# A change to a kernel

A Trainium2 kernel in raw Bass. Each change is traced through the code before it is run; then its result is given, and at the end why.

## The inputs

From the reference program:

~~~python
D_MODEL = 1024
BATCH = 1
SEQ = 256
DEPTH = 1
CHUNK = 64
EPS = 1e-6
GLA_HEADS = 4
GLA_DK = 128
GLA_DV = 128
GLA_LOWRANK = 16
GLA_TAU = 16.0
GLA_QK = GLA_HEADS * GLA_DK
GLA_V = GLA_HEADS * GLA_DV
SGU_GROUPS = 4
SGU_GROUP_DIM = 128
SGU_BLOCK = 128
SGU_W = SGU_GROUPS * SGU_GROUP_DIM
PEER_HEADS = 8
PEER_DKEY = 256
PEER_NKEYS = 128
PEER_TOPK = 16
PEER_EXPERTS = PEER_NKEYS * PEER_NKEYS
PEER_TOKEN_BLOCK = 128
IN_COLS = (GLA_QK, GLA_QK, GLA_V, GLA_V, GLA_LOWRANK, SGU_W, SGU_W, D_MODEL, D_MODEL)
IN_WIDTH = sum(IN_COLS)
GRID_W = 64
CTX_LEN = 256
RET_HEADS = 4
RET_DK = 256
RET_DV = 512
RET_CHUNK = 128
FOURIER_GROUPS = 4
FOURIER_DG = 256
D_FF = 2816
ROPE_BASE = 10000.0
N_MOD = 9
RET_QK = RET_HEADS * RET_DK
RET_V = RET_HEADS * RET_DV
FOURIER_W = FOURIER_GROUPS * FOURIER_DG
IN_COLS_2 = 2 * RET_QK + 2 * RET_V + FOURIER_W + 2 * D_MODEL
_drawn_inputs = setup_inputs
def setup_inputs(seed=0):
    out = dict(first_inputs(seed))
    for name, value in second_inputs(seed + 1).items():
        if name != "x":
            out[name + "_2"] = value
    return out
def setup_inputs(seed=0):
    import zlib
    import numpy as np
    out = dict(_drawn_inputs(seed))
    spreads = {}
    factors = {'gla_norm_g': 3.865,
     'sgu_ln_g': 6.014,
     'sgu_ln_b': 6.093,
     'sgu_b': 3.85,
     'final_g': 2.771,
     'c_ctx_2': 3.789,
     'b_ada_2': 3.154,
     'norm_ffn1_2': 8.0,
     'norm_mix_2': 8.0,
     'ret_gn_w_2': 25.823,
     'norm_ffn2_2': 31.095,
     'norm_final_2': 8.103}
    for name, (base, spread) in spreads.items():
        noise = np.random.default_rng([zlib.crc32(name.encode()), seed]).standard_normal(out[name].shape)
        drawn = base * np.exp(spread * noise) if base else spread * noise
        out[name] = __import__('jax').numpy.asarray(drawn.astype(out[name].dtype))
    for name, factor in factors.items():
        out[name] = (out[name] * factor).astype(out[name].dtype)
    return out
~~~

## The kernel

This version passes the check below. Parts that the changes do not touch are left out, as marked.

~~~python
import concourse.bass as bass
from concourse import mybir
from contextlib import ExitStack
F32 = mybir.dt.float32
F32R = mybir.dt.float32r
U32 = mybir.dt.uint32
ACT = mybir.ActivationFunctionType
ALU = mybir.AluOpType
AXX = mybir.AxisListType.X
P = 128
D = 1024
KB = D // P
T = 256
TT = T // P
EPS = 1e-6
HEADS = 4
CHUNK = 64
NCK = T // CHUNK
TAU = 16.0
PEER_HEADS, TOPK, NKEYS = 8, 16, 128
SLOTS = PEER_HEADS * TOPK
NEG = -3.0e38
FF = 2816 // P
RH, RV = 4, 512
N_MOD = 9
MODB = N_MOD * KB
PRE = 32
PRE_ROW = NKEYS - PRE
NE = NKEYS - PRE
UNITS = T // 8
ADA_UNITS = UNITS - 2
ORDER = [
# ... lines 33 to 53 left out
NCH = _n
COLS = {}
# ... lines 56 to 60 left out
NCOLS = _n
N_GLA, N_PEER, N_CTX1, N_FINAL, N_FFN1, N_MIX, N_CTXMIX, N_FFN2, N_LAST = range(9)
SPLIT_NORM = {n: i for i, n in enumerate((N_GLA, N_PEER, N_CTX1, N_FFN1, N_MIX, N_CTXMIX, N_FFN2))}
NORM_BANK = (4, 4, 3, 4, 4, 0, 4, 4, 0)
CTX_E = NE - 10
def ada_through(n):
    return min(MODB, (n + 1) * MODB // ADA_UNITS)
def at(first, step, it):
    return first if it is None else it * step + first
class Tally:
    def __init__(self, eng, sem, spacer=None):
        self.eng, self.sem, self.spacer, self.n, self.it, self.per = eng, sem, spacer, 0, None, 0
    def link(self, ins):
        self.n += 1
        ins.then_inc(self.sem, 1)
        self.eng.wait_ge(self.sem, at(self.n, self.per, self.it))
    def apart(self):
        self.eng.sem_inc(self.spacer, 1)
    def begin(self, it, per):
        self.it, self.per, self.start = it, per, self.n
    def end(self, rounds):
        assert self.n - self.start == self.per, (self.n - self.start, self.per)
        self.n = self.start + self.per * rounds
        self.it, self.per = None, 0
class Sems(dict):
    def __init__(self, nc, ctx):
        self.nc, self.ctx = nc, ctx
    def __missing__(self, name):
        self[name] = self.ctx.enter_context(self.nc.semaphore(name))
        return self[name]
def build(nc, a, out):
    ctx = ExitStack()
    with ctx:
        s = Sems(nc, ctx)
        base = 16512
        place = [0]
        def sb(name, shape, offset=None, dt=F32):
            size = 4
            for d in shape[1:]:
                size *= d
            if offset is None:
                offset = place[0]
            place[0] = offset + (size + 31) // 32 * 32
            return nc.alloc_sbuf_tensor_at(name, shape, dt, offset=base + offset)
        RAW = sb("RAW", [P, 4, 1024], 0)
        WH = sb("WH", [P, 4, 1024], dt=F32R)
        WL = sb("WL", [P, 4, 1024], dt=F32R)
        H = sb("H", [P, KB, T])
        XH = sb("XH", [P, KB, T], dt=F32R)
        XL = sb("XL", [P, KB, T], dt=F32R)
        AHP = place[0]
        AH = sb("AH", [P, 2, T], dt=F32R)
        AL = sb("AL", [P, 2, T], dt=F32R)
        REG = place[0]
        G = sb("G", [P, NKEYS, T])
        CL = sb("CL", [P, NCOLS])
        MOD = sb("MOD", [P, MODB, 2])
        SCG = sb("SCG", [P, 3, KB, 2])
        GH = sb("GH", [P, 2, KB, 2])
        ONES = sb("ONES", [P, P])
        IDP = sb("IDP", [P, P])
        EPSC = sb("EPSC", [P, 1])
        LGD = sb("LGD", [P, 4, 8])
        CS2 = sb("CS2", [P, KB, 2])
        CS = sb("CS", [P, KB, 32])
        SELM = sb("SELM", [P, 2])
        assert base + place[0] <= nc.sbuf_usable_end
        PROJ = sb("PROJ", [P, 28, T], REG)
        KT = sb("KT", [P, TT, 512])
        VT = sb("VT", [P, TT, 512])
        SV = sb("SV", [P, TT, 512])
        ALR = sb("ALR", [32, T])
        WA2 = sb("WA2", [17, 512])
        LG1 = sb("LG1", [P, TT, 512])
        LOGA = sb("LOGA", [P, TT, 512])
        EXS = sb("EXS", [P, TT, 512])
        ST = sb("ST", [P, NCK, HEADS * P])
        DEC = sb("DEC", [P, HEADS, NCK])
        OG = sb("OG", [P, HEADS, T])
# ... lines 140 to 142 left out
        RMS = sb("RMS", [P, T])
        UM = sb("UM", [P, P])
        BONES = sb("BONES", [P, 2])
        WST = sb("WST", [P, 4, P])
        BS = sb("BS", [1, 512])
        LNG = sb("LNG", [P, 512])
        LNB = sb("LNB", [P, 512])
        ST6 = sb("ST6", [P, TT, 6])
        MV = sb("MV", [P, TT, 2])
        TMPM = sb("TMPM", [P, 2, T])
        MG = sb("MG", [P, KB, T])
        KEEP = REG + 131072 - 8192
        assert place[0] <= KEEP
        K12T = sb("K12T", [P, 2, P], KEEP)
        QT = sb("QT", [P, 4, T])
        assert place[0] <= REG + 131072
        MH = sb("MH", [P, KB, T], REG + 28672, dt=F32R)
        ML = sb("ML", [P, KB, T], dt=F32R)
        SC = sb("SC", [P, 16, TT, NKEYS], REG)
        STG = sb("STG", [P, 2, 2, TT, NKEYS])
        STG2 = sb("STG2", [P, 2, 2, TT, NKEYS])
        V16 = sb("V16", [P, 2, 2, TT, TOPK])
        I16 = sb("I16", [P, 2, 2, TT, TOPK], dt=U32)
        assert place[0] <= REG + 28672
        CAND = sb("CAND", [P, 2, TT, TOPK, TOPK], REG + 28672)
        CAND2 = sb("CAND2", [P, 2, TT, TOPK, TOPK])
        CV = sb("CV", [P, 2, TT, TOPK])
        CI = sb("CI", [P, 2, TT, TOPK], dt=U32)
        VAL = sb("VAL", [P, TT, PEER_HEADS, TOPK])
        CIU = sb("CIU", [P, TT, PEER_HEADS, TOPK], dt=U32)
        IAU = sb("IAU", [P, 2, TT, PEER_HEADS, TOPK], dt=U32)
        IAF = sb("IAF", [P, 2, TT, PEER_HEADS, TOPK])
        IF = sb("IF", [P, 2, TT, PEER_HEADS, TOPK])
        EQ = sb("EQ", [P, PEER_HEADS, TOPK, TOPK])
        SEL = sb("SEL", [P, 3, TT, PEER_HEADS, TOPK])
        GSUM = sb("GSUM", [P, TT, PEER_HEADS])
        IOTA16 = sb("IOTA16", [P, TOPK])
        assert place[0] <= REG + PRE_ROW * 1024
        OJ = [sb("OJ0", [P, 8, P], 16384 + 3 * 4096), sb("OJ1", [P, 8, P], 16384)]
        OI = [sb("OI0", [P, 8, P], 32768 + 3 * 4096), sb("OI1", [P, 8, P], 32768)]
        MROW = sb("MROW", [P, 2, 512], 32768 + 2 * 4096)
        SLT = sb("SLT", [P, 3, T], AHP)
        IOTA = sb("IOTA", [P, P])
        assert place[0] <= REG
        HX = sb("HX", [P, KB, 2 * T], 57344)
        XH2 = sb("XH2", [P, KB * 2 * T], REG, dt=F32R)
        XL2 = sb("XL2", [P, KB * 2 * T], dt=F32R)
        R2 = place[0]
        HIDH = sb("HIDH", [P, FF, 2 * T], R2, dt=F32R)
        HIDL = sb("HIDL", [P, FF, 2 * T], dt=F32R)
        TA = sb("TA", [P, 2, 2 * T])
        HT = sb("HT", [P, 2, 2 * T])
        TMP16 = sb("TMP16", [P, KB, 2 * T], R2)
        RMS5 = sb("RMS5", [P, 2 * T])
        CTX = sb("CTX", [P, KB, T])
        POUT = sb("POUT", [P, TT, D], REG + 102400)
        assert place[0] <= REG + 131072
        YRH = sb("YRH", [P, 16, T], R2, dt=F32R)
        YRL = sb("YRL", [P, 16, T], dt=F32R)
        GS = sb("GS", [P, 16, T])
        R3 = place[0]
        QR = sb("QR", [P, 2, T])
        KR = sb("KR", [P, 2, 2 * T])
        VR = sb("VR", [P, 4, RV])
        SG = sb("SG", [P, 4, T])
        EF = sb("EF", [P, 4, T])
        EB = sb("EB", [P, 4, T])
        PT = sb("PT", [P, 4, T])
        ON = sb("ON", [P, TT, RV])
        YT = sb("YT", [P, 4, T])
        RT = sb("RT", [P, 4, T])
        MASK = sb("MASK", [P, 2, 2, T])
        ROPE = sb("ROPE", [P, 2, T])
        assert place[0] <= REG + 131072
        FT = sb("FT", [P, TT, D], R3)
        AB = sb("AB", [P, KB, 2 * T])
        DFTL = sb("DFTL", [P, TT, 2 * T])
        DFTD = sb("DFTD", [P, 2, 2, T])
        YFH = sb("YFH", [P, KB, T], dt=F32R)
        YFL = sb("YFL", [P, KB, T], dt=F32R)
        assert place[0] <= REG + 131072
        MG2 = sb("MG2", [P, KB, T], R3)
        TMP2 = sb("TMP2", [P, 2, T])
        DIST = sb("DIST", [P, 2, 4, T], 49152)
        IDENT2 = sb("IDENT2", [P, P], 73728)
        OST6 = sb("OST6", [P, TT, 6])
        OMV = sb("OMV", [P, TT, 2])
        assert place[0] <= REG
        ps = ctx.enter_context(nc.psum_tensor("ps", [P, 8, 512], F32))
        def col(name, k):
            return CL[:, COLS[name] + k:COLS[name] + k + 1]
        X_, C_ = slice(0, T), slice(T, 2 * T)
# ... lines 235 to 241 left out
        chunk_done = s["chunk_done"]
        ring_evac = s["ring_evac"]
        ADA, ADA_END = C0["ada"], C0["ada"] + MODB
        def split_index(c):
            return c if c < ADA else c - MODB
        U_ALR, U_FEAT = 3, 4
        U_BRANCH = U_FEAT + 28
        U_WOUT = U_BRANCH + 8
        U_WQ = U_WOUT + 8
        U_PRE = U_WQ + 16
        U_GATES = U_PRE + PRE
        U_PROJ = U_GATES + 16
        U_WOUT2 = U_PROJ + 8
        U_END = U_WOUT2 + 8
# ... lines 256 to 258 left out
            def load(slot, c, count=0):
                sp.dma_start(RAW[:, slot, :], a["wstream"][c]).then_inc(landed[slot], 16)
# ... lines 261 to 290 left out
        def _(pool):
# ... lines 292 to 296 left out
            pool.wait_ge(ring_evac, U_WOUT)
            pool.iota(IOTA16[:, :], [[1, TOPK]], 0, 0, allow_small_or_imprecise_dtypes=True).then_inc(s["iota_ready"], 1)
            pool.wait_ge(s["iota_ready"], 1)
            pool.iota(IOTA[:, :], [[1, P]], 0, 0, allow_small_or_imprecise_dtypes=True).then_inc(s["iota_ready"], 1)
            pool.wait_ge(s["pool_consts"], 4)
            pool.memset(CS[:, :, :], 0.0).then_inc(s["cs_zeroed"], 1)
# ... lines 303 to 321 left out
        def _(act):
            step = Tally(act, s["act_step"])
            def split_hi(c, it=None, n=0):
                slot = c % 4
                act.wait_ge(landed[slot], at(16 * (c // 4 + 1), 4 * n, it))
                if c >= 4:
                    act.wait_ge(chunk_done, at(c - 3, n, it))
                act.activation(WH[:, slot, :], RAW[:, slot, :], ACT.Copy).then_inc(hi_ready, 1)
            def norm_square(n, k, src, tmp):
                act.activation(tmp[:, k, :], src[:, k, :], ACT.Square).then_inc(s["norm_sq"], 1)
            def norm_root(n, rms):
                act.wait_ge(s["norm_sum"], n + 1)
                act.activation(rms, ps[:, NORM_BANK[n], 0:T], ACT.Sqrt, bias=EPSC[:, 0:1],
                               scale=1.0 / D).then_inc(s["norm_rms"], 1)
            def norm_round(n, k, tmp, xh, shift=None):
                act.wait_ge(s["norm_out"], n * KB + k + 1)
                if shift is None:
                    ins = act.activation(xh[:, k, :], tmp[:, k, :], ACT.Copy)
                else:
                    ins = act.activation(xh[:, k, :], tmp[:, k, :], ACT.Identity, bias=shift(k))
                ins.then_inc(s["norm_hi"], 1)
            def norm(n, src, tmp, rms, xh, ready, shift=None):
                for k in range(KB):
                    act.wait_ge(ready[0], ready[1](k))
                    norm_square(n, k, src, tmp)
                norm_root(n, rms)
                if xh is not None:
                    for k in range(KB):
                        norm_round(n, k, tmp, xh, shift)
# ... lines 351 to 359 left out
            for c in range(0, 13):
                split_hi(c + 2)
                if c in (4, 8, 12):
                    n = c // 4 - 1
                    act.wait_ge(chunk_done, c + 1)
                    act.activation((KT, VT, SV)[n][:, :, :], ps[:, 4 + 2 * (n % 2):6 + 2 * (n % 2), :],
                                   (ACT.Copy, ACT.Copy, ACT.Gelu_apprx_tanh)[n]).then_inc(s["tok_ready"], 1)
            def glu(round_):
                if round_ == 0:
# ... lines 369 to 380 left out
                elif round_ == 4:
                    act.wait_ge(s["o_ready"], 1)
                    o_ps = ps[:, 4:6, :].rearrange("p b (h t) -> p (b h) t", t=T)
                    act.activation(OG[:, :, :], o_ps, ACT.Copy, scale=float(P) ** -0.5).then_inc(s["og_ready"], 1)
                    act.activation(SQ2[:, :, :], o_ps, ACT.Square, scale=float(P) ** -0.5).then_inc(s["og_sq"], 1)
                elif round_ == 5:
# ... lines 387 to 389 left out
            for n, func in enumerate((ACT.Copy, ACT.Silu, ACT.Gelu_apprx_tanh) + 4 * (ACT.Sigmoid,)):
                for j in range(4):
# ... lines 392 to 397 left out
                    if n == 6 and j == 2:
                        act.wait_ge(s["ya_ready"], 1)
                        act.activation(MH[:, 0:4, :], OG[:, :, :], ACT.Copy).then_inc(s["y_hi"], 1)
            act.wait_ge(s["yb_ready"], 1)
            act.activation(MH[:, 4:8, :], PROJ[:, 8:12, :], ACT.Copy).then_inc(s["y_hi"], 1)
            def merged_hi(m):
                act.wait_ge(s["mg_ready"], m + 1)
                act.activation(XH[:, m, :], MG[:, m, :], ACT.Copy).then_inc(s["m_hi"], 1)
            for m in range(KB):
                split_hi(C0["branch"] + m + 2)
# ... lines 408 to 414 left out
            def query(c, j, it):
                act.wait_ge(chunk_done, at(c + 1, 4, it))
                act.wait_ge(s["scores_ready"], at(j + 1, 4, it))
                act.activation(QT[:, j, :], ps[:, (U_WQ + j) % 4, 0:T], ACT.Copy).then_inc(ring_evac, 1)
            def scores(i, j, it):
                act.wait_ge(s["scores_ready"], at(j + 5, 4, it) if it is not None else i + 5)
                dst = SC[:, bass.ds(it * 4 + j, 1), :, :] if it is not None else SC[:, i:i + 1, :, :]
                act.activation(dst, ps[:, 4 + j, 0:2 * P].rearrange("p (o a k) -> p o a k", o=1, a=TT),
                               ACT.Copy).then_inc(s["sc_ready"], 1)
            act.sem_inc(s["sc_ready"], 4)
            with act.Fori(0, 3) as it:
# ... lines 426 to 431 left out
            for j in range(4):
# ... lines 433 to 435 left out
                act.wait_ge(s["scores_ready"], 13 + j)
                act.activation(QT[:, j, :], ps[:, (U_WQ + j) % 4, 0:T], ACT.Copy).then_inc(ring_evac, 1)
                if j:
                    scores(11 + j, j - 1, None)
# ... lines 440 to 447 left out
            for i in range(PRE):
# ... lines 449 to 451 left out
                act.wait_ge(chunk_done, c + 1)
                act.activation(G[:, PRE_ROW + i, :], ps[:, (U_PRE + i) % 4, 0:T],
                               ACT.Gelu_apprx_tanh).then_inc(ring_evac, 1)
                if i == 20:
                    act.wait_ge(s["vals_ready"], 1)
                    act.activation(VAL[:, :, :, :], VAL[:, :, :, :], ACT.Exp).then_inc(s["val_exp"], 1)
                if i == PRE - 5:
                    act.wait_ge(s["slots_turned"], 1)
                    act.activation(SLT[:, 0:2, :], ps[:, 4, :].rearrange("p (a t) -> p a t", t=T), ACT.Copy)
                    act.activation(SLT[:, 2, :], ps[:, 5, 0:T], ACT.Copy).then_inc(s["slots_ready"], 1)
            act.sem_inc(s["g_ready"], 2)
            done = 0
            for n in range(UNITS):
                act.wait_ge(s["onehot_used"], n + 3)
                act.activation(G[:, 0:PRE_ROW, 8 * n:8 * n + 8],
                               ps[:, 2 * (n % 2):2 * (n % 2) + 2, :].rearrange("p b (t i) -> p i (b t)", t=4)[:, 0:PRE_ROW, :],
                               ACT.Copy).then_inc(s["g_ready"], 1)
                while done < MODB // 4 and ada_through(n) >= 4 * done + 4:
                    act.wait_ge(chunk_done, ADA + 4 * done + 4)
                    if done >= 2:
                        act.wait_ge(s["row_turned"], done - 1)
                    act.activation(MROW[:, done % 2, :], ps[:, 6 + done % 2, :], ACT.Copy).then_inc(s["mrow_ready"], 1)
                    done += 1
            PC = C0["peer"]
            PQ = PC + PRE
            def pre_hi(i, it=None):
                if it is not None or i >= 2:
                    act.wait_ge(chunk_done, at(PC + 2 + i - 2 + 1, 4, it))
                src = G[:, PRE_ROW + i, :] if it is None else G[:, bass.ds(it * 4 + (PRE_ROW + i), 1), :]
                dst = AH[:, i % 2, :] if it is None else AH[:, i % 2, :].unsqueeze(1)
                act.activation(dst, src, ACT.Copy).then_inc(s["a_hi"], 1)
            def expert_hi(e, it=None):
                act.wait_ge(s["gated_ready"], at(e + 1, 4, it))
                act.wait_ge(chunk_done, at(PQ + 3 + 2 * (e - 2) + 1, 8, it) if e >= 2 else PQ + e + 1)
                src = G[:, e, :] if it is None else G[:, bass.ds(it * 4 + e, 1), :]
                dst = AH[:, e % 2, :] if it is None else AH[:, e % 2, :].unsqueeze(1)
                act.activation(dst, src, ACT.Copy).then_inc(s["a_hi"], 1)
            for c in range(4):
                split_hi(PC + c)
            act.wait_ge(s["gm_ready"], UNITS + 2)
            pre_hi(0)
            act.wait_ge(chunk_done, PC + 1)
            act.activation(ps[:, 0, 0:T], ps[:, 0, 0:T], ACT.Gelu_apprx_tanh).then_inc(s["gelu_ready"], 1)
            split_hi(PC + 4)
            pre_hi(1)
            with act.Fori(0, PRE // 4 - 1) as it:
                for i in range(1, 5):
                    split_hi(PC + 4 + i, it, 4)
                    pre_hi(i + 1, it)
            for i in range(PRE - 3, PRE):
                split_hi(PC + 4 + i)
                if i < PRE - 1:
                    pre_hi(i + 1)
                else:
                    expert_hi(0)
            def pair(e, it=None):
                split_hi(PQ + 4 + 2 * e, it, 8)
                act.wait_ge(chunk_done, at(PQ + 2 * e + 1, 8, it) if e else PC + 2)
                act.activation(ps[:, (e + 1) % 4, 0:T], ps[:, (e + 1) % 4, 0:T],
                               ACT.Gelu_apprx_tanh).then_inc(s["gelu_ready"], 1)
                split_hi(PQ + 5 + 2 * e, it, 8)
                expert_hi(e + 1, it)
            for e in range(2):
                pair(e)
            with act.Fori(0, (CTX_E - 2) // 4) as it:
                for e in range(2, 6):
                    pair(e, it)
            tmp_c, xh_c = TMP16[:, :, C_], XH2_16[:, :, C_]
            for e in range(CTX_E, NE - 2):
                pair(e)
                i = e - CTX_E
                if i < 2:
                    act.wait_ge(s["ctx_early"], 16)
                    for k in range(4 * i, 4 * i + 4):
                        norm_square(N_CTX1, k, CTX, tmp_c)
                elif i == 2:
                    norm_root(N_CTX1, RMS5[:, C_])
                elif i in (5, 6):
                    for k in range(4 * (i - 5), 4 * (i - 5) + 4):
                        norm_round(N_CTX1, k, tmp_c, xh_c, lambda k: MOD[:, k, 1:2])
            split_hi(C0["up1"])
            act.wait_ge(chunk_done, PQ + 2 * (NE - 2) + 1)
            act.activation(ps[:, (NE - 1) % 4, 0:T], ps[:, (NE - 1) % 4, 0:T],
                           ACT.Gelu_apprx_tanh).then_inc(s["gelu_ready"], 1)
            expert_hi(NE - 1)
            split_hi(C0["up1"] + 1)
            act.wait_ge(chunk_done, C0["up1"])
            act.activation(POUT[:, 0, :].rearrange("p (h d) -> p h d", h=2), ps[:, 4:6, :], ACT.Copy).then_inc(s["pout_act"], 1)
            norm(N_FINAL, H, TMP16[:, :, X_], RMS5[:, X_], None, (s["peer_added"], lambda k: k // 2 + 1))
            split_hi(C0["up1"] + 2)
            split_hi(C0["up1"] + 3)
            def ffn(n, up, down, width):
                def up_block(f, i0, it=None, ahead=True):
                    c = up + 2 * (i0 + f)
                    if ahead:
                        split_hi(c + 2, it, 4)
                        split_hi(c + 3, it, 4)
                    act.wait_ge(chunk_done, at(c + 1, 4, it))
                    act.activation(TA[:, f, 0:width], ps[:, 2 * f, 0:width],
                                   ACT.Silu).then_inc(s["ffn_silu"], 1)
                    act.wait_ge(s["ffn_prod"], at(n * FF + i0 + f + 3, 2, it))
                    dst = HIDH[:, bass.ds(it * 2 + (i0 + f), 1), 0:width] if it is not None else HIDH[:, i0 + f:i0 + f + 1, 0:width]
                    act.activation(dst, HT[:, f, 0:width].unsqueeze(1), ACT.Copy).then_inc(s["ffn_hi"], 1)
                if n == 0:
                    up_block(0, 0, ahead=False)
                    up_block(1, 0)
                i0 = 0 if n else 2
# ... lines 559 to 584 left out
            HC = C0["heads"]
            act.wait_ge(s["tables_landed"], 64)
            with act.Fori(0, RH) as it:
# ... lines 588 to 594 left out
                act.wait_ge(s["qk_ready"], at(1, 1, it))
                act.activation(KR[:, :, T:2 * T], ps[:, 2:4, T:2 * T], ACT.Copy).then_inc(s["kctx_ready"], 1)
                for j in range(4, 8):
                    split_hi(HC + j + 2, it, 12)
                act.wait_ge(chunk_done, at(HC + 8, 12, it))
                act.activation(VR[:, :, :], ps[:, 4:8, :], ACT.Copy).then_inc(s["v_ready"], 1)
                for j in range(8, 12):
                    split_hi(HC + j + 2, it, 12)
# ... lines 603 to 610 left out
                act.wait_ge(s["yt_ready"], at(2, 1, it))
                act.activation(YRH[:, bass.ds(it * 4, 4), :], YT[:, :, :], ACT.Copy).then_inc(s["yr_hi"], 1)
            def gate(i, it=None):
                act.wait_ge(chunk_done, at(C0["gates"] + i + 1, 4, it))
                dst = GS[:, i:i + 1, :] if it is None else GS[:, bass.ds(it * 4 + i, 1), :]
                act.activation(dst, ps[:, (U_GATES + i) % 4, 0:T].unsqueeze(1), ACT.Sigmoid).then_inc(ring_evac, 1)
# ... lines 617 to 624 left out
            for c in range(8):
                split_hi(C0["four"] + c + 2)
                if c in (3, 7):
# ... lines 628 to 631 left out
                    act.activation(FT[:, :, n * 512:n * 512 + 512], ps[:, 4 + 2 * n:6 + 2 * n, :],
                                   ACT.Copy).then_inc(s["ft_ready"], 1)
            for n in range(KB):
                act.wait_ge(s["dft_tok"], n + 1)
                act.activation(AB[:, n, :], ps[:, 4 + n % 4, :], ACT.Copy).then_inc(s["ab_ready"], 1)
            act.wait_ge(s["dft_feat"], 1)
            act.activation(YFH[:, :, :], ps[:, 4:8, :].rearrange("p b (g t) -> p (b g) t", t=T),
                           ACT.Copy).then_inc(s["yf_hi"], 1)
            with act.Fori(0, 2) as it:
                for j in range(4):
# ... lines 642 to 644 left out
                    act.activation(XH2_8[:, bass.ds(it * 4 + j, 1), :], MG2[:, bass.ds(it * 4 + j, 1), :],
                                   ACT.Copy).then_inc(s["m2_hi"], 1)
            with act.Fori(0, 2) as it:
                for j in range(4):
# ... lines 649 to 654 left out
        def _(dve):
            step = Tally(dve, s["dve_step"], s["dve_spacer"])
            def split_lo(c, it=None, n=0):
                slot = c % 4
                dve.wait_ge(hi_ready, at(split_index(c) + 1, n, it))
                dve.tensor_tensor(WL[:, slot, :], RAW[:, slot, :], WH[:, slot, :].bitcast(F32),
                                  ALU.subtract).then_inc(lo_ready, 1)
            def norm_inverse(n, rms):
                dve.wait_ge(s["norm_rms"], n + 1)
                step.link(dve.reciprocal(rms, rms))
            def norm_scale(n, k, src, dst, rms, gain):
                dve.scalar_tensor_tensor(dst[:, k, :], src[:, k, :], gain(k), rms,
                                         ALU.mult, ALU.mult).then_inc(s["norm_out"], 1)
            def norm_rest(n, k, tmp, xh, xl, shift):
                dve.wait_ge(s["norm_hi"], SPLIT_NORM[n] * KB + k + 1)
                if shift is None:
                    ins = dve.tensor_tensor(xl[:, k, :], tmp[:, k, :], xh[:, k, :].bitcast(F32), ALU.subtract)
                else:
                    ins = dve.scalar_tensor_tensor(xl[:, k, :], tmp[:, k, :], shift(k), xh[:, k, :].bitcast(F32),
                                                   ALU.add, ALU.subtract)
                ins.then_inc(s["norm_lo"], 1)
            def norm(n, src, tmp, rms, xh, xl, gain, shift=None):
                norm_inverse(n, rms)
                for k in range(KB):
                    norm_scale(n, k, src, tmp, rms, gain)
                    if xh is not None and k:
                        norm_rest(n, k - 1, tmp, xh, xl, shift)
                if xh is not None:
                    norm_rest(n, KB - 1, tmp, xh, xl, shift)
# ... lines 684 to 767 left out
            def merged_lo(m):
                dve.wait_ge(s["m_hi"], m + 1)
                dve.tensor_tensor(XL[:, m, :], MG[:, m, :], XH[:, m, :].bitcast(F32),
                                  ALU.subtract).then_inc(s["m_lo"], 1)
            for m in range(KB):
# ... lines 773 to 776 left out
                dve.wait_ge(ring_evac, U_BRANCH + m + 1)
                dve.tensor_tensor(MG[:, m, :], TMPM[:, 0, :], TMPM[:, 1, :], ALU.add).then_inc(s["mg_ready"], 1)
                dve.wait_ge(s["mg_ready"], m + 1)
                if m:
                    merged_lo(m - 1)
            merged_lo(KB - 1)
            with dve.Fori(0, 2) as it:
                for j in range(4):
# ... lines 785 to 787 left out
                    dve.tensor_tensor(H[:, m, :], ps[:, (U_WOUT + j) % 4, 0:T].unsqueeze(1), H[:, m, :],
                                      ALU.add).then_inc(ring_evac, 1)
            norm(N_PEER, H, TMP8, RMS[:, :], XH, XL, lambda k: col("norm2", k))
            def top(part, first, heads, sc):
# ... lines 792 to 894 left out
            def onehots(n):
# ... lines 896 to 902 left out
                for t in range(8):
                    own = slice(8 * n + t, 8 * n + t + 1)
                    ins = dve.tensor_scalar(OI[q][:, t, :], IOTA[:, :], SLT[:, 0, own], SLT[:, 2, own],
                                            ALU.is_equal, ALU.mult)
                ins.then_inc(s["onehot_ready"], 1)
            def gated_rows(n):
                dve.wait_ge(s["g_ready"], n + 3)
                g = G[:, PRE_ROW:NKEYS, 8 * n:8 * n + 8]
                rows = ps[:, 2 * (n % 2):2 * (n % 2) + 2, :].rearrange("p b (t i) -> p i (b t)", t=4)
                dve.tensor_tensor(g, rows[:, PRE_ROW:NKEYS, :], g, ALU.mult).then_inc(s["gm_ready"], 1)
            dve.sem_inc(s["gm_ready"], 2)
            onehots(0)
# ... lines 915 to 919 left out
            PC = C0["peer"]
            dve.wait_ge(lo_ready, ADA)
            split_lo(PC)
            dve.wait_ge(s["row_turned"], MODB // 4)
            bada = CL[:, COLS["bada"]:COLS["bada"] + MODB].unsqueeze(2).to_broadcast([P, MODB, 2])
            step.link(dve.tensor_tensor(MOD[:, :, :], ps[:, 5, T:T + 2 * MODB].rearrange("p (m c) -> p m c", c=2),
                                        bada, ALU.add))
            dve.sem_inc(s["mod_ready"], 1)
            for c in range(1, 4):
                split_lo(PC + c)
            PQ = PC + PRE
            def expert(e, it=None):
                q = e % 4
                dve.wait_ge(s["gelu_ready"], at(e + 1, 4, it))
                g = G[:, e:e + 1, :] if it is None else G[:, bass.ds(it * 4 + e, 1), :]
                dve.tensor_tensor(g, ps[:, q, 0:T].unsqueeze(1), g, ALU.mult).then_inc(s["gated_ready"], 1)
            def row_lo(p, row, it=None):
                g = G[:, row:row + 1, :] if it is None else G[:, bass.ds(it * 4 + row, 1), :]
                dve.wait_ge(s["a_hi"], at(p + 1, 4, it))
                dve.tensor_tensor(AL[:, p % 2:p % 2 + 1, :], g, AH[:, p % 2:p % 2 + 1, :].bitcast(F32),
                                  ALU.subtract).then_inc(s["a_lo"], 1)
            def pre_lo(i, it=None):
                row_lo(i, PRE_ROW + i, it)
            def expert_lo(e, it=None):
                row_lo(PRE + e, e, it)
            pre_lo(0)
            for n, name in enumerate(("ffn1", "mix", "ffn2")):
                sc = MOD[:, 24 * n + 8:24 * n + 16, :]
                dve.scalar_tensor_tensor(SCG[:, n, :, :], sc, 1.0,
                                         CL[:, COLS[name]:COLS[name] + KB].unsqueeze(2).to_broadcast([P, KB, 2]),
                                         ALU.add, ALU.mult)
            dve.tensor_scalar(GH[:, 0, :, :], MOD[:, 16:24, :], 0.5, None, ALU.mult)
            step.link(dve.tensor_scalar(GH[:, 1, :, :], MOD[:, 64:72, :], 0.5, None, ALU.mult))
            split_lo(PC + 4)
            pre_lo(1)
            with dve.Fori(0, PRE // 4 - 1) as it:
                for i in range(1, 5):
                    split_lo(PC + 4 + i, it, 4)
                    pre_lo(i + 1, it)
            for i in range(PRE - 3, PRE):
                split_lo(PC + 4 + i)
                if i < PRE - 1:
                    pre_lo(i + 1)
            dve.wait_ge(s["g_ready"], UNITS + 2)
            expert(0)
            expert_lo(0)
            def pair(e, it=None):
                split_lo(PQ + 4 + 2 * e, it, 8)
                expert(e + 1, it)
                split_lo(PQ + 5 + 2 * e, it, 8)
                expert_lo(e + 1, it)
            for e in range(2):
                pair(e)
            with dve.Fori(0, (CTX_E - 2) // 4) as it:
                for e in range(2, 6):
                    pair(e, it)
            tmp_c = TMP16[:, :, C_]
            for e in range(CTX_E, NE - 2):
                pair(e)
                i = e - CTX_E
                if i == 3:
                    norm_inverse(N_CTX1, RMS5[:, C_])
                elif i in (4, 5):
                    for k in range(4 * (i - 4), 4 * (i - 4) + 4):
                        norm_scale(N_CTX1, k, CTX, tmp_c, RMS5[:, C_], lambda k: SCG[:, 0, k, 1:2])
                elif i in (6, 7):
                    for k in range(4 * (i - 6), 4 * (i - 6) + 4):
                        norm_rest(N_CTX1, k, tmp_c, XH2_16[:, :, C_], XL2_16[:, :, C_], lambda k: MOD[:, k, 1:2])
            split_lo(C0["up1"])
            expert(NE - 1)
            expert_lo(NE - 1)
            split_lo(C0["up1"] + 1)
            dve.sem_inc(s["ffn_prod"], 2)
            dve.wait_ge(chunk_done, C0["up1"])
            dve.tensor_copy(POUT[:, 1, :].rearrange("p (h d) -> p h d", h=2), ps[:, 6:8, :]).then_inc(s["pout_dve"], 1)
            dve.wait_ge(s["pout_turned"], 1)
            for b in range(4):
                hb = H[:, 2 * b:2 * b + 2, :]
                dve.tensor_tensor(hb, hb, ps[:, 4 + b, :].rearrange("p (g t) -> p g t", t=T),
                                  ALU.add).then_inc(s["peer_added"], 1)
            norm(N_FINAL, H, HX[:, :, X_], RMS5[:, X_], None, None, lambda k: col("final", k))
            split_lo(C0["up1"] + 2)
            split_lo(C0["up1"] + 3)
            def ffn(n, up, down, width):
                def up_block(f, i0, it=None, ahead=True):
                    c = up + 2 * (i0 + f)
                    if ahead:
                        split_lo(c + 2, it, 4)
                        split_lo(c + 3, it, 4)
                    dve.wait_ge(chunk_done, at(c + 2, 4, it))
                    dve.wait_ge(s["ffn_silu"], at(n * FF + i0 + f + 1, 2, it))
                    dve.tensor_tensor(HT[:, f, 0:width], TA[:, f, 0:width], ps[:, 2 * f + 1, 0:width],
                                      ALU.mult).then_inc(s["ffn_prod"], 1)
                    dve.wait_ge(s["ffn_hi"], at(n * FF + i0 + f + 1, 2, it))
                    b = slice(i0 + f, i0 + f + 1) if it is None else bass.ds(it * 2 + (i0 + f), 1)
                    dve.tensor_tensor(HIDL[:, b, 0:width], HT[:, f, 0:width].unsqueeze(1),
                                      HIDH[:, b, 0:width].bitcast(F32), ALU.subtract).then_inc(s["ffn_lo"], 1)
                if n == 0:
                    up_block(0, 0, ahead=False)
                    up_block(1, 0)
                i0 = 0 if n else 2
# ... lines 1021 to 1034 left out
                for m, half in order:
                    src = ps[:, m, half * T:half * T + T] if n == 0 else ps[:, 4 + m // 2, (m % 2) * T:(m % 2) * T + T]
                    dst = HX[:, m, half * T:half * T + T]
                    ins = dve.scalar_tensor_tensor(dst, src, GH[:, n, m, half:half + 1], dst, ALU.mult, ALU.add)
                    if (m, half) != (0, 1):
                        ins.then_inc(s["hx_ready"], 1)
# ... lines 1041 to 1049 left out
            HC = C0["heads"]
# ... lines 1051 to 1117 left out
            with dve.Fori(0, 2) as it:
                for j in range(4):
# ... lines 1120 to 1128 left out
                    dve.tensor_tensor(MG2[:, m, :], TMP2[:, 0:1, :], TMP2[:, 1:2, :],
                                      ALU.add).then_inc(s["mg2_ready"], 1)
                    dve.wait_ge(s["m2_hi"], at(j + 1, 4, it))
                    dve.tensor_tensor(XL2_8[:, m, :], MG2[:, m, :], XH2_8[:, m, :].bitcast(F32),
                                      ALU.subtract).then_inc(s["m2_lo"], 1)
            with dve.Fori(0, 2) as it:
                for j in range(4):
# ... lines 1136 to 1138 left out
                    dve.scalar_tensor_tensor(HX[:, m, 0:T], ps[:, (U_WOUT2 + j) % 4, 0:T].unsqueeze(1),
                                             MOD[:, bass.ds(it * 4 + (40 + j), 1), 0], HX[:, m, 0:T],
                                             ALU.mult, ALU.add).then_inc(ring_evac, 1)
            norm(N_FFN2, HX[:, :, X_], TMP16[:, :, X_], RMS5[:, X_], XH2_8, XL2_8,
                 lambda k: SCG[:, 2, k, 0:1], lambda k: MOD[:, 48 + k, 0:1])
# ... lines 1144 to 1146 left out
        def _(pe):
            def split_ready(c, it=None, n=0):
                pe.wait_ge(lo_ready, at(split_index(c) + 1, n, it))
            def bank_free(u, it=None, n=4):
                if u >= 4:
                    pe.wait_ge(ring_evac, at(u - 3, n, it))
            def product(dst, wh, wl, xh, xl, start, stop, check=True):
                pe.matmul(dst, wh, xh, start=start, stop=False, skip_group_check=not check)
                pe.matmul(dst, wh, xl, start=False, stop=False, skip_group_check=not check)
                return pe.matmul(dst, wl, xh, start=False, stop=stop, skip_group_check=not check)
            def feature_chunk(c, dst, xh, xl, it=None, n=0, k0=0, start=True, stop=True, norm=None, parts=None,
                              done=True):
                split_ready(c, it, n)
                slot = c % 4
                for k in range(KB):
                    if norm is not None:
                        pe.wait_ge(s["norm_lo"], SPLIT_NORM[norm] * KB + k + 1)
                    if parts is not None:
                        pe.wait_ge(parts, k + 1)
                    w = slice(k * P, k * P + P)
                    ins = product(dst, WH[:, slot, w], WL[:, slot, w], xh[:, k0 + k, :], xl[:, k0 + k, :],
                                  start and k == 0, stop and k == KB - 1)
                if done:
                    ins.then_inc(chunk_done, 1)
# ... lines 1171 to 1183 left out
            def norm_sum(n, tmp):
                for k in range(KB):
                    pe.wait_ge(s["norm_sq"], n * KB + k + 1)
                    ins = pe.matmul(ps[:, NORM_BANK[n], 0:T], ONES[:, :], tmp[:, k, :], start=(k == 0), stop=(k == KB - 1))
                ins.then_inc(s["norm_sum"], 1)
# ... lines 1189 to 1270 left out
            def scores(j, it):
                pe.wait_ge(ring_evac, at(U_WQ + j + 1, 4, it))
                pe.wait_ge(s["sc_ready"], at(j + 1, 4, it))
                for tt in range(TT):
                    ins = pe.matmul(ps[:, 4 + j, tt * P:tt * P + P], QT[:, j, tt * P:tt * P + P], K12T[:, j % 2, :],
                                    start=True, stop=True)
                ins.then_inc(s["scores_ready"], 1)
            pe.sem_inc(s["scores_ready"], 4)
            with pe.Fori(0, 4) as it:
                for j in range(4):
                    bank_free(U_WQ + j, it)
                    feature_chunk(C0["wq"] + j, ps[:, (U_WQ + j) % 4, 0:T], XH, XL, it, 4, norm=None if j else N_PEER)
                    if j:
                        scores(j - 1, it)
                scores(3, it)
            def pre_up(i, it=None):
                bank_free(U_PRE + i, it)
                feature_chunk(C0["pre"] + i, ps[:, (U_PRE + i) % 4, 0:T], XH, XL, it, 4)
            with pe.Fori(0, PRE // 4 - 1) as it:
                for i in range(4):
# ... lines 1291 to 1300 left out
            def mod_chunk(i):
                c, bank = ADA + i, 6 + (i // 4) % 2
                pe.wait_ge(landed[c % 4], 16 * (c // 4 + 1))
                for kk in range(2):
                    k = 2 * (i % 4) + kk
                    rows = slice(32 * (k % 4), 32 * (k % 4) + 32)
                    ins = pe.matmul(ps[rows, bank, :], CS[:, k, :], RAW[:, c % 4, kk * 512:kk * 512 + 512],
                                    start=(k < 4), stop=(k >= 4))
                ins.then_inc(chunk_done, 1)
            def turn_row(g):
                pe.wait_ge(s["mrow_ready"], g + 1)
                for i in range(4):
                    m = T + 2 * (4 * g + i)
                    ins = pe.matmul(ps[:, 5, m:m + 2], MROW[:, g % 2, i * P:i * P + P], SELM[:, :], start=True, stop=True)
                ins.then_inc(s["row_turned"], 1)
                return ins
            pe.wait_ge(s["cs_ready"], 1)
            pe.wait_ge(s["const_landed"], 16 * 12)
            pe.wait_ge(ring_evac, U_GATES)
            pe.sem_inc(s["onehot_used"], 2)
            done = 0
            for n in range(UNITS):
                q = n % 2
                pe.wait_ge(s["onehot_ready"], n + 1)
                pe.wait_ge(s["g_ready"], n + 1)
                pe.wait_ge(s["gm_ready"], n + 1)
                for t in range(8):
                    ins = pe.matmul(ps[:, 2 * q + t // 4, (t % 4) * P:(t % 4) * P + P], OJ[q][:, t, :], OI[q][:, t, :],
                                    start=True, stop=True)
                ins.then_inc(s["onehot_used"], 1)
                while done < ada_through(n):
                    if done >= 8 and done % 4 == 0:
                        pe.wait_ge(s["mrow_ready"], done // 4 - 1)
                    mod_chunk(done)
                    done += 1
                    if done >= 6 and done % 4 == 2:
                        turn_row(done // 4 - 1)
            turn_row(MODB // 4 - 1)
            PC = C0["peer"]
            def up(e, c, it=None):
                feature_chunk(c, ps[:, e % 4, 0:T], XH, XL, it, 8)
            def down(e, p, c, it=None, n=8, first=False, last=False):
                split_ready(c, it, n)
                pe.wait_ge(s["a_lo"], at(p + 1, 4, it))
                for tt in range(TT):
                    for half in range(2):
                        t, d = slice(tt * P, tt * P + P), slice(half * 512, half * 512 + 512)
                        dst = ps[:, 4 + 2 * tt + half, :]
                        pe.matmul(dst, AH[:, e % 2, t], WH[:, c % 4, d], start=first, stop=False)
                        pe.matmul(dst, AL[:, e % 2, t], WH[:, c % 4, d], start=False, stop=False)
                        ins = pe.matmul(dst, AH[:, e % 2, t], WL[:, c % 4, d], start=False, stop=last)
                ins.then_inc(chunk_done, 1)
            PQ = PC + PRE
            pe.wait_ge(s["g_ready"], UNITS + 2)
            pe.wait_ge(s["gm_ready"], UNITS + 2)
            up(0, PC)
            up(1, PC + 1)
            pe.wait_ge(s["mod_ready"], 1)
            down(0, 0, PC + 2, first=True)
            with pe.Fori(0, PRE // 4 - 1) as it:
                for i in range(1, 5):
                    down(i, i, PC + 2 + i, it, 4)
            for i in range(PRE - 3, PRE):
                down(i, i, PC + 2 + i)
            def pair(e, it=None):
                if e >= 2:
                    pe.wait_ge(s["gated_ready"], at(e - 1, 4, it))
                up(e + 2, PQ + 2 + 2 * e, it)
                down(e, PRE + e, PQ + 3 + 2 * e, it)
            for e in range(2):
                pair(e)
            with pe.Fori(0, (CTX_E - 2) // 4) as it:
                for e in range(2, 6):
                    pair(e, it)
            for e in range(CTX_E, NE - 2):
                if e == CTX_E + 3:
                    pe.wait_ge(s["norm_rms"], N_CTX1 + 1)
                pair(e)
                if e == CTX_E + 1:
                    norm_sum(N_CTX1, TMP16[:, :, C_])
            down(NE - 2, NKEYS - 2, C0["up1"] - 2)
            down(NE - 1, NKEYS - 1, C0["up1"] - 1, last=True)
            def context_up(j):
                split_ready(C0["up1"] + j)
                for k in range(KB):
                    w = slice(k * P, k * P + P)
                    product(ps[:, j, C_], WH[:, (C0["up1"] + j) % 4, w], WL[:, (C0["up1"] + j) % 4, w],
                            XH2_16[:, k, C_], XL2_16[:, k, C_], k == 0, k == KB - 1)
            pe.wait_ge(s["ffn_prod"], 2)
            pe.wait_ge(s["norm_lo"], (SPLIT_NORM[N_CTX1] + 1) * KB)
            context_up(0)
            pe.wait_ge(s["pout_act"], 1)
# ... lines 1393 to 1403 left out
            def ffn(n, upc, downc, width, xh, xl):
# ... lines 1405 to 1413 left out
                pe.wait_ge(s["ffn_lo"], FF * (n + 1))
                def hidden(c, k, it=None, step_=4, first=False, last=False):
                    split_ready(c, it, step_)
                    kk = slice(k, k + 1) if it is None else bass.ds(it * 4 + k, 1)
                    for m in range(KB):
                        w = slice(m * P, m * P + P)
                        if width > T:
                            dst, opens = ps[:, m, :].unsqueeze(1), True
                        else:
                            dst, opens = ps[:, 4 + m // 2, (m % 2) * T:(m % 2) * T + T].unsqueeze(1), m % 2 == 0
                        ins = product(dst, WH[:, c % 4, w], WL[:, c % 4, w], HIDH[:, kk, 0:width], HIDL[:, kk, 0:width],
                                      first and opens, last, check=False)
                    ins.then_inc(chunk_done, 1)
                hidden(downc, 0, first=True)
                with pe.Fori(0, 5) as it:
                    for j in range(4):
                        hidden(downc + 1 + j, 1 + j, it)
                hidden(downc + 21, 21, last=True)
            ffn(0, C0["up1"], C0["down1"], 2 * T, XH2_16, XL2_16)
            norm_sum(N_MIX, TMP16[:, :, X_])
            pe.wait_ge(s["hx_ready"], 2 * KB - 1)
            norm_sum(N_CTXMIX, TMP16[:, :, C_])
            HC = C0["heads"]
            pe.sem_inc(s["pv_ready"], 1)
            def gate(i, it=None):
                bank_free(U_GATES + i, it)
                feature_chunk(C0["gates"] + i, ps[:, (U_GATES + i) % 4, 0:T], XH2_16[:, :, 0:T], XL2_16[:, :, 0:T], it, 4)
            def head(it, first=False, last=False):
                pe.wait_ge(s["sg_ready"], it + 1)
                if first:
# ... lines 1444 to 1534 left out
    def features(w):
        k, n = w.shape
        return w.reshape(k // P, P, n // P, P).transpose(2, 1, 0, 3).reshape(n // P, P, -1)
    def tokens(w):
        return w.reshape(4, 2, P, 512).transpose(0, 2, 1, 3).reshape(4, P, 1024)
    def vec(v):
        return v.reshape(-1, P).T
# ... lines 1542 to 1548 left out
    up = features(x["peer_u"][0].T)
# ... lines 1550 to 1558 left out
    def ffn(w13, w2):
        f = features(w13).reshape(2, FF, P, 1024).transpose(1, 0, 2, 3).reshape(2 * FF, P, 1024)
        return [f, w2.reshape(FF, P, D)]
# ... lines 1562 to 1575 left out
    def acts(v):
        return v.T.reshape(KB, P, T).transpose(1, 0, 2)
# ... lines 1578 to 1614 left out
def kernel(**inputs):
# ... lines 1616 to 1621 left out
    for n, v in laid.items():
        arrays[f"in_{n}"] = v
        args[n] = nc.dram_tensor(f"in_{n}", v.shape, mybir.dt.from_np(v.dtype), kind="ExternalInput").ap()
    out = nc.dram_tensor("out_0", (P, KB, T), F32, kind="ExternalOutput").ap()
# ... lines 1626 to 1630 left out
~~~

## The check

Each version is built for the chip and then run in the instruction-level simulator with its race detector on. The run must end, and the outputs must be finite and agree with the reference within bounds. A version can fail by a data race, a semaphore race, a deadlock, NaN or inf, wrong values, a read of memory that it has not written, or a refusal by the build. The simulator fills memory that was never written with NaN and refuses most reads of bytes that still belong to an earlier tile.

## Change 1, to the kernel above

~~~diff
--- before.py
+++ after.py
@@ -106,8 +106,8 @@
         WH = sb("WH", [P, 4, 1024], dt=F32R)
         WL = sb("WL", [P, 4, 1024], dt=F32R)
         H = sb("H", [P, KB, T])
-        XH = sb("XH", [P, KB, T], dt=F32R)
-        XL = sb("XL", [P, KB, T], dt=F32R)
+        XHL = sb("XHL", [P, 2, KB, T], dt=F32R)
+        XH, XL = XHL[:, 0, :, :], XHL[:, 1, :, :]
         AHP = place[0]
         AH = sb("AH", [P, 2, T], dt=F32R)
         AL = sb("AL", [P, 2, T], dt=F32R)
@@ -195,6 +195,7 @@
         TMP16 = sb("TMP16", [P, KB, 2 * T], R2)
         RMS5 = sb("RMS5", [P, 2 * T])
         CTX = sb("CTX", [P, KB, T])
+        UT = sb("UT", [P, 2, T], REG + PRE_ROW * 1024)
         POUT = sb("POUT", [P, TT, D], REG + 102400)
         assert place[0] <= REG + 131072
         YRH = sb("YRH", [P, 16, T], R2, dt=F32R)
@@ -504,9 +505,17 @@
                     pre_hi(i + 1)
                 else:
                     expert_hi(0)
+            def up_rest(e, it=None):
+                act.wait_ge(chunk_done, at(PQ + 2 * (e - 1) + 1, 8, it))
+                act.activation(UT[:, e % 2, :], ps[:, e % 4, T:2 * T], ACT.Copy).then_inc(s["up_half"], 1)
             def pair(e, it=None):
+                if e:
+                    up_rest(e + 1, it)
                 split_hi(PQ + 4 + 2 * e, it, 8)
-                act.wait_ge(chunk_done, at(PQ + 2 * e + 1, 8, it) if e else PC + 2)
+                if e:
+                    act.wait_ge(s["up_sum"], at(e, 4, it))
+                else:
+                    act.wait_ge(chunk_done, PC + 2)
                 act.activation(ps[:, (e + 1) % 4, 0:T], ps[:, (e + 1) % 4, 0:T],
                                ACT.Gelu_apprx_tanh).then_inc(s["gelu_ready"], 1)
                 split_hi(PQ + 5 + 2 * e, it, 8)
@@ -529,8 +538,9 @@
                 elif i in (5, 6):
                     for k in range(4 * (i - 5), 4 * (i - 5) + 4):
                         norm_round(N_CTX1, k, tmp_c, xh_c, lambda k: MOD[:, k, 1:2])
+            up_rest(NE - 1)
             split_hi(C0["up1"])
-            act.wait_ge(chunk_done, PQ + 2 * (NE - 2) + 1)
+            act.wait_ge(s["up_sum"], NE - 2)
             act.activation(ps[:, (NE - 1) % 4, 0:T], ps[:, (NE - 1) % 4, 0:T],
                            ACT.Gelu_apprx_tanh).then_inc(s["gelu_ready"], 1)
             expert_hi(NE - 1)
@@ -963,7 +973,12 @@
             dve.wait_ge(s["g_ready"], UNITS + 2)
             expert(0)
             expert_lo(0)
+            def up_sum(e, it=None):
+                dve.wait_ge(s["up_half"], at(e - 1, 4, it))
+                dve.tensor_tensor(ps[:, e % 4, 0:T], ps[:, e % 4, 0:T], UT[:, e % 2, :], ALU.add).then_inc(s["up_sum"], 1)
             def pair(e, it=None):
+                if e:
+                    up_sum(e + 1, it)
                 split_lo(PQ + 4 + 2 * e, it, 8)
                 expert(e + 1, it)
                 split_lo(PQ + 5 + 2 * e, it, 8)
@@ -985,6 +1000,7 @@
                 elif i in (6, 7):
                     for k in range(4 * (i - 6), 4 * (i - 6) + 4):
                         norm_rest(N_CTX1, k, tmp_c, XH2_16[:, :, C_], XL2_16[:, :, C_], lambda k: MOD[:, k, 1:2])
+            up_sum(NE - 1)
             split_lo(C0["up1"])
             expert(NE - 1)
             expert_lo(NE - 1)
@@ -1339,6 +1355,16 @@
             PC = C0["peer"]
             def up(e, c, it=None):
                 feature_chunk(c, ps[:, e % 4, 0:T], XH, XL, it, 8)
+            def up_wide(e, c, it=None):
+                split_ready(c, it, 8)
+                both = ps[:, e % 4, :].rearrange("p (a t) -> p a t", a=2)
+                for k in range(KB):
+                    w = slice(k * P, k * P + P)
+                    pe.matmul(both, WH[:, c % 4, w], XHL[:, :, k, :], start=(k == 0), stop=(k == KB - 1),
+                              skip_group_check=True)
+                    ins = pe.matmul(ps[:, e % 4, 0:T], WL[:, c % 4, w], XH[:, k, :], start=False, stop=(k == KB - 1),
+                                    skip_group_check=True)
+                ins.then_inc(chunk_done, 1)
             def down(e, p, c, it=None, n=8, first=False, last=False):
                 split_ready(c, it, n)
                 pe.wait_ge(s["a_lo"], at(p + 1, 4, it))
@@ -1365,7 +1391,7 @@
             def pair(e, it=None):
                 if e >= 2:
                     pe.wait_ge(s["gated_ready"], at(e - 1, 4, it))
-                up(e + 2, PQ + 2 + 2 * e, it)
+                up_wide(e + 2, PQ + 2 + 2 * e, it)
                 down(e, PRE + e, PQ + 3 + 2 * e, it)
             for e in range(2):
                 pair(e)
~~~

### Trace

1. The hunks, in order.
   - Allocation: `XH` and `XL` become views of one tile `XHL [P, 2, KB, T]`, F32R.
   - Allocation: `UT [P, 2, T]` is placed at `REG + PRE_ROW * 1024`.
   - act: `up_rest` copies `ps[:, e % 4, T:2 * T]` to `UT[:, e % 2, :]` and increments `up_half`. `pair` calls it for e >= 1, and the wait before the gelu becomes `up_sum`. The tail for expert NE-1 changes likewise.
   - dve: `up_sum` adds `UT` into `ps[:, e % 4, 0:T]` and increments `up_sum`, in `pair` for e >= 1 and in the tail.
   - pe: `up_wide` sends one 512-column matmul and one 256-column matmul per k. `pair` calls it for experts 2 to 95.

2. Views. `XH` was 8*256*4 = 8192 bytes and `XL` the next 8192. `XHL` has 16384 bytes, with halves at the same addresses, so `AHP` stays at 73728. `XHL[:, 0, :, :]` drops one dim and leaves [P, 8, 256], so `XH[:, m, :].bitcast(F32)` and `xh[:, k0 + k, :]` keep their shapes. Some users of `XH` may sit in left-out lines; the verdict does not rest on them. The bytes `XHL[:, 1, k, :]` are those that `norm(N_PEER, H, TMP8, RMS[:, :], XH, XL, ...)` writes through `XL`. They are ordered before the peer work by the `norm_lo` waits at the wq chunks, on the same pe queue.

3. Place of `UT`. PRE_ROW = 96, so `UT` covers REG+98304 to REG+100352, exactly G rows 96 and 97. `POUT` starts at REG+102400. `CTX` ends at 32768+16384+2048+8192 = REG+59392. The next allocation gives its own offset, so `place[0]` passes nothing on. Do rows 96 and 97 still hold wanted data? They are pre rows 0 and 1, read by `pre_hi(0)`, `pre_hi(1)`, `pre_lo(0)` and `pre_lo(1)`.
   The first write is `up_rest(2)` in act `pair(1)`, after `chunk_done` >= PQ+2*1+1 = PQ+3. That count comes after pe has run all 32 pre downs, each behind `pe.wait_ge(s["a_lo"], at(p + 1, 4, it))`; `a_lo` in turn follows `a_hi`. Both readers have completed.

4. Later users of those bytes. `HIDL` runs from REG+77824 to REG+122880 and covers `UT`. The last read of `UT` is dve `up_sum(95)`. act waits `up_sum` >= 94 before the last gelu, and dve waits for that `gelu_ready` in `expert(95)`. The later `HIDL` write is therefore ordered through semaphores, not through queue order alone.

5. Chunk counts. `up_wide(e+2)` uses chunk PQ+2+2e, so expert x uses chunk PQ+2x-2 and is done at count PQ+2x-1. `up_rest(x)` waits PQ+2(x-1)+1 = PQ+2x-1.
   First: x=2 gives PQ+3. In the Fori, e=2, it=0 gives x=3 and PQ+5; it=1 gives PQ+13, for x=7. Last: x=95 gives PQ+189. Each matches.
   Bank and slot indices inside the Fori use the unshifted x. The step of 4 keeps x % 4 and x % 2 right.

6. `up_half` and `up_sum` counts. `up_rest(2)` makes `up_half` 1, and `up_sum(2)` waits e-1 = 1. `up_sum(2)` makes `up_sum` 1, and act `pair(1)` waits at(1). In the loop, e=2, it=20 stands for pair 82: the wait is 82, which `up_sum(83)` delivers. The tail waits NE-2 = 94, and `up_sum(95)` is the 94th. Each semaphore has one incrementing engine and grows monotonically, so no other increment can meet a wait.

7. Experts 0 and 1 keep the narrow `up`. act `pair(0)` handles expert 1 with no `up_rest`, waiting PC+2, and dve `pair(0)` skips `up_sum`. Experts 2 to 95 are all wide: pe `pair(93)` issues 95, and act and dve pick 95 up after their loops. The boundaries agree.

8. Can the new order block? act `pair(e)` now waits PQ+2e+1 before `split_hi(PQ+4+2e)`. That split already waits chunk_done c-3 = PQ+2e+1, the same count, so no stronger wait is added in front of it.
   dve `up_sum(e+1)` goes before `split_lo(PQ+4+2e)` and needs only `up_half`. The up chunk behind it, PQ+2e, was split in `pair(e-2)`. pe reaches that chunk after `gated_ready` e-2, that is, after `expert(e-3)`, which is earlier on dve. No cycle.
   Around the norm: pe `norm_sum` after pair 87 needs act's squares after pair 87. act pair 87 needs `up_wide(88)`, issued in pe pair 86, and down 86. `norm_root` after act pair 88 needs `up_wide(89)` from pe pair 87. pe pair 89 then waits `norm_rms`. This goes through.

9. `UT` reuse. `up_rest(x)` overwrites the slot of x-2. act in `pair(x-2)` waited `up_sum` >= x-2, which includes `up_sum(x-1)` and so also `up_sum(x-2)`. The read is finished.

10. PSUM reuse. pe `pair(e)` writes bank (e+2)%4 after `gated_ready` >= e-1, which means `expert(e-2)`, the previous user, is done. That expert follows gelu, `up_sum` and `up_half`, so the read of columns T:2T is done too. For `up_wide(2)` and `up_wide(3)`, the earlier bank users are the one-hot rows, closed by `pe.wait_ge(s["gm_ready"], UNITS + 2)` and the `g_ready` wait.
    `norm_sum(N_CTX1)` writes bank 3 after pe `down(87)`, whose `a_lo` wait follows `expert(87)`. `up_wide(91)`, the next in bank 3, is behind `norm_rms`.

11. Collisions between engines. The Trainium skill's PSUM page says that two engines on one bank and quadrant collide even at different columns. For expert x the bank sees pe, then act `up_rest`, dve `up_sum`, act gelu, dve `expert`, with a semaphore wait between each two. The downs use banks 4 to 7. pe may meanwhile write the bank of x+1. For it to wrap to x+4 it must pass `gated_ready` >= x+1, so expert x is through. The tail `context_up(0)` on bank 0 columns T:2T is behind `ffn_prod` 2, after `expert_lo(95)`. No pair is left unordered.

12. Accumulation bits. Does the 256-column matmul of k=0 add or overwrite? The Trainium skill's PSUM page says `first_mm` clears the whole bank's bits and sets those it writes. `both` covers all 512 columns at k=0, so `WL` times `XH` finds its bits set and adds. Later k use start=False. Columns 0:T hold WH·XH + WL·XH and columns T:2T hold WH·XL. Their sum is the old three products, regrouped. The last matmul of each range carries stop=True, and `skip_group_check=True` covers the mixed ranges.

13. Operand legality. The moving operand `XHL[:, :, k, :]` is [P, 2, 256], 512 columns, partitions in dim 0, step 2048 elements. The output is [P, 2, 256] in one 2 KiB bank, matching. The dve add has one PSUM and one SBUF input and an fp32 output in PSUM, within the one-PSUM-input rule. The act copy from PSUM to SBUF is ordinary. Every `UT` slot is written by `up_rest` before `up_sum` reads it.

14. Weighing. No fault appeared. The riskiest new access is act's write of `UT` over G rows 96 and 97, closed by `pe.wait_ge(s["a_lo"], at(p + 1, 4, it))` in front of the chunks that `up_rest` waits for. Next is the mixed-width accumulation, closed by the full-width start at k=0. What remains is how the builder treats the interleaved groups and users of `XH` in left-out lines. The forecast is that this version passes.

Verdict before the run: it passes the check (chance of passing: 88 in 100).

### Result

The version passed the check.

## Why change 1 passed

A near version read memory that it had not written, or went out of bounds:

~~~text
RuntimeError: Attempt to read data for sbuf tensor XHL_55 (id: 12) accessed memory that's potentially conflicting with
  - XH_53 (line 104, 
~~~

From that version to this one:

~~~diff
--- before.py
+++ after.py
@@ -107,7 +107,6 @@
         WL = sb("WL", [P, 4, 1024], dt=F32R)
         H = sb("H", [P, KB, T])
-        XH = sb("XH", [P, KB, T], dt=F32R)
-        XL = sb("XL", [P, KB, T], dt=F32R)
-        XHL = sb("XHL", [P, 2, KB, T], place[0] - 2 * KB * T * 4, dt=F32R)
+        XHL = sb("XHL", [P, 2, KB, T], dt=F32R)
+        XH, XL = XHL[:, 0, :, :], XHL[:, 1, :, :]
         AHP = place[0]
         AH = sb("AH", [P, 2, T], dt=F32R)
~~~

The place most easily broken is the wide operand in `up_wide`, `XHL[:, :, k, :]`, which reads hi and lo halves in one matmul. The bytes are written earlier through `XH` and `XL`: the printed call `norm(N_PEER, H, TMP8, RMS[:, :], XH, XL, ...)` passes both. The rule comes from the check: the simulator refuses most reads of bytes that still belong to an earlier tile. Having the right addresses is not enough.

`XH, XL = XHL[:, 0, :, :], XHL[:, 1, :, :]` keeps this right. Both names are views of one tensor, so the writes are `XHL`'s own.

The near version kept `XH` and `XL` as separate tensors and laid `XHL` over them with `place[0] - 2 * KB * T * 4`, the same 16384 bytes. Its run stopped on a read of "sbuf tensor XHL_55" "potentially conflicting with" `XH_53`, the separate tensor. The message is cut off there; the read is likely the wide moving operand in `up_wide`.

The other new alias, `UT` over G rows 96 and 97, is both written and read as `UT`. Its first write waits for `chunk_done` PQ+3, behind all 32 pre downs and their `a_lo` waits.

On a chip. No chip run of this version is shown, and a pass in the simulator leaves that open.

The trace in hindsight. The forecast was right. No step's conclusion proved false here. One sentence of step 8 is too wide: the chunk PQ+2e is split in `pair(e-2)` only from e = 2 on, and at e = 1 the chunk PQ+2 is split by `split_lo(PC + 4 + i)` at i = 30, also earlier on dve, so there is still no cycle. Step 2 bears on the deciding place: it notes that the names become views. But its argument that the bytes "are those that" the norm writes "through `XL`" is about addresses, and would clear the refused near version as well; ownership by name was not argued. Step 14 put `UT` first, a sound closure but not the place where the near version broke. The result settles, in the simulator, the two doubts left in step 14: the builder took the mixed-width groups, and users of `XH` in left-out lines accept the views. Step 2 set those users aside without guessing.

To carry over. When two buffers are joined so that one operand can span both, check that the old names are views of the new tensor and not separate tensors at the same addresses, since this simulator refuses reads by owner.
